# A change to a kernel

A Trainium2 kernel in Tile. Each change is traced through the code before it is run; then its result is given, and at the end why.

## The inputs

From the reference program:

~~~python
D_MODEL = 2048
BATCH = 1
SEQ = 256
DEPTH = 1
N_META = 16
EPS = 1e-6
GDN_QK_HEADS = 16
GDN_V_HEADS = 32
GDN_HEAD_DIM = 128
GDN_CONV = 4
GDN_CHUNK = 64
ATT_HEADS = 16
ATT_KV_HEADS = 2
ATT_HEAD_DIM = 128
IDX_HEADS = 16
IDX_HEAD_DIM = 128
TOPK_MAX = 256
Q_BLOCK = 128
NEG = -1e30
ROPE_THETA = 500000.0
ROPE_FRACTION = 4
D_FF = 3 * D_MODEL
FFN_CONV = 3
GDN_QK_W = GDN_QK_HEADS * GDN_HEAD_DIM
GDN_V_W = GDN_V_HEADS * GDN_HEAD_DIM
GDN_CONV_W = 2 * GDN_QK_W + GDN_V_W
ATT_Q_W = ATT_HEADS * ATT_HEAD_DIM
ATT_KV_W = ATT_KV_HEADS * ATT_HEAD_DIM
IDX_Q_W = IDX_HEADS * IDX_HEAD_DIM
IN_SPLITS = (GDN_QK_W, GDN_QK_W, GDN_V_W,
             GDN_V_W, GDN_V_HEADS, GDN_V_HEADS,
             ATT_Q_W, ATT_KV_W, ATT_KV_W,
             IDX_Q_W, IDX_HEAD_DIM, IDX_HEADS,
             D_MODEL, D_MODEL)
D_IN = sum(IN_SPLITS)
kernel_name = 'hybrid_gdn_dsa_gated_block'
_drawn_inputs = setup_inputs
def setup_inputs(seed: int = 0) -> dict:
    key = jax.random.key(seed)
    ks = jax.random.split(key, 18)
    f32 = jnp.float32
    def nrm(k, shape, scale):
        return jax.random.normal(k, shape, f32) * scale
    def gain(k, shape):
        return 1.0 + 0.05 * jax.random.normal(k, shape, f32)
    last_tap = (jnp.arange(FFN_CONV) == FFN_CONV - 1).astype(f32)[:, None]
    return {
        'x': nrm(ks[0], (BATCH, SEQ, D_MODEL), 1.0),
        'meta_tokens': nrm(ks[1], (N_META, D_MODEL), 1.0),
        'mix_pre_g': gain(ks[2], (DEPTH, D_MODEL)),
        'w_in': nrm(ks[3], (DEPTH, D_MODEL, D_IN), D_MODEL ** -0.5),
        'gdn_conv_w': nrm(ks[4], (DEPTH, GDN_CONV, GDN_CONV_W), GDN_CONV ** -0.5),
        'gdn_a_log': jnp.log(jax.random.uniform(ks[5], (DEPTH, GDN_V_HEADS), f32, 1.0, 16.0)),
        'gdn_dt_bias': nrm(ks[6], (DEPTH, GDN_V_HEADS), 0.1),
        'gdn_norm_g': gain(ks[7], (DEPTH, GDN_HEAD_DIM)),
        'w_branch_gdn': nrm(ks[8], (DEPTH, GDN_V_W, D_MODEL), GDN_V_W ** -0.5),
        'w_branch_att': nrm(ks[9], (DEPTH, ATT_Q_W, D_MODEL), ATT_Q_W ** -0.5),
        'w_out': nrm(ks[10], (DEPTH, D_MODEL, D_MODEL), D_MODEL ** -0.5),
        'mix_post_g': gain(ks[11], (DEPTH, D_MODEL)),
        'ffn_pre_g': gain(ks[12], (DEPTH, D_MODEL)),
        'w_up': nrm(ks[13], (DEPTH, D_MODEL, 2 * D_FF), D_MODEL ** -0.5),
        'ffn_conv_w': nrm(ks[14], (DEPTH, FFN_CONV, 2 * D_FF), 0.3) + last_tap,
        'ffn_conv_b': nrm(ks[15], (DEPTH, 2 * D_FF), 0.02),
        'w_down': nrm(ks[16], (DEPTH, D_FF, D_MODEL), D_FF ** -0.5),
        'ffn_post_g': gain(ks[17], (DEPTH, D_MODEL)),
    }
def setup_inputs(seed=0):
    import zlib
    import numpy as np
    out = dict(_drawn_inputs(seed))
    spreads = {}
    factors = {'gdn_dt_bias': 3.502, 'ffn_conv_b': 3.934}
    for name, (base, spread) in spreads.items():
        noise = np.random.default_rng([zlib.crc32(name.encode()), seed]).standard_normal(out[name].shape)
        drawn = base * np.exp(spread * noise) if base else spread * noise
        out[name] = __import__('jax').numpy.asarray(drawn.astype(out[name].dtype))
    for name, factor in factors.items():
        out[name] = (out[name] * factor).astype(out[name].dtype)
    return out
~~~

## The kernel

This version passes the check below. Parts that the changes do not touch are left out, as marked.

~~~python
import math
from contextlib import ExitStack
import numpy as np
import concourse.bass as bass
from concourse import mybir
F = mybir.dt.float32
FR = mybir.dt.float32r
AF = mybir.ActivationFunctionType
OP = mybir.AluOpType
AX = mybir.AxisListType
P = 128
L = 272
Q0 = 14
NQ = L - Q0
D = 2048
KT = D // P
DH = 128
NEG = -1e30
TAKEN = -3.0e38
FIRST = 3.0e38
TOPK = min(256, L // 4)
LNEXP = "natural_log_exp_and_others"
_C = dict(gq=0, gk=2048, gv=4096, gz=8192, gb=12288, ga=12320, aq=12352, ak=14400, av=14656,
          iq=14912, ik=16960, iw=17088, gate_gdn=17104, gate_att=19152)
def _w_in_units():
    a = [("misc", 0), ("ik", 0), ("ak", 0), ("ak", 1), ("av", 0), ("av", 1)]
    a += [("iq", h) for h in range(16)] + [("aq", h) for h in range(16)]
    kq = lambda lo: [(n, h) for h in range(lo, lo + 8) for n in ("gk", "gq")]
    vz = lambda lo: [(n, h + e) for h in range(lo, lo + 16, 2) for n in ("gv", "gz") for e in (0, 1)]
    gates = [(n, c) for n in ("gate_att", "gate_gdn") for c in range(16)]
    return a + kq(0) + gates[:10] + vz(0) + kq(8) + gates[10:22] + vz(16) + gates[22:]
W_IN = _w_in_units()
def _ffn_units():
    a = []
    for t in range(3):
        for i in range(16):
            a += [("ug", 16 * t + i), ("uv", 16 * t + i)]
            if t and i == 1:
                a += [("down", (t - 1, c)) for c in range(16)]
    return a + [("down", (2, c)) for c in range(16)]
UNITS = W_IN + [("batt", c) for c in range(16)] + [("bgdn", (c, h)) for c in range(16) for h in range(2)]
UNITS += [("wout", c) for c in range(16)] + _ffn_units()
GROUPS = {0: 3, UNITS.index(("batt", 0)): 2, UNITS.index(("wout", 0)): 2, UNITS.index(("ug", 0)): 2}
_K, _nk = {}, 0
for _n, _w in (("ident", 128), ("suf", 128), ("bd", 128), ("bd16", 8), ("rc", L), ("rs", L), ("sp", 16), ("lnd", 1)):
    _K[_n] = slice(_nk, _nk + _w)
    _nk += _w
_M, _nm = {}, 0
for _n, _w in (("mix_pre", 16), ("mix_post", 16), ("ffn_pre", 16), ("ffn_post", 16), ("gconv", 256),
# ... lines 50 to 70 left out
class Stream:
    RAW, HI, LO = 3, 5, 4
    def __init__(self, tc, ctx, w):
# ... lines 74 to 80 left out
        self.raw = ctx.enter_context(tc.tile_pool(name="wraw", bufs=self.RAW))
        self.hi_p = ctx.enter_context(tc.tile_pool(name="whi", bufs=self.HI))
        self.lo_p = ctx.enter_context(tc.tile_pool(name="wlo", bufs=self.LO))
        self.t, self.h, self.p = {}, {}, {}
        self.loaded = self.rounded = self.made = 0
    def load(self, upto):
        while self.loaded < min(upto, len(UNITS)):
            u = self.loaded
            self.t[u] = self.raw.tile([P, KT, P], F, name="wraw", tag="wraw")
            self.nc.sync.dma_start(out=self.t[u], in_=self.w[u])
            self.loaded += 1
    def load_rows(self, u, a, b):
        if not a:
            self.t[u] = self.raw.tile([P, KT, P], F, name="wraw", tag="wraw")
            self.loaded += 1
        self.nc.sync.dma_start(out=self.t[u][:, a:b, :], in_=self.w[u, :, a:b, :])
    def split_rows(self, s, a, b):
        if not a:
            self.p[s] = [p.tile([P, 8, P], FR, name=n, tag=n) for p, n in ((self.hi_p, "whi"), (self.lo_p, "wlo"))]
            self.rounded += 1
            self.made += 1
        hi, lo = (t[:, a:b, :] for t in self.p[s])
        src = self.part(s)[:, a:b, :]
        self.nc.scalar.activation(hi, src, AF.Copy)
        self.nc.vector.tensor_tensor(out=lo, in0=src, in1=hi.bitcast(F), op=OP.subtract)
    def part(self, s):
        u, h = self.order[s]
        return self.t[u][:, 8 * h:8 * h + 8, :]
    def round(self, upto):
        while self.rounded < min(upto, self.n):
            s = self.rounded
            self.h[s] = self.hi_p.tile([P, 8, P], FR, name="whi", tag="whi")
            self.nc.scalar.activation(self.h[s], self.part(s), AF.Copy)
            self.rounded += 1
    def rest(self, upto):
        while self.made < min(upto, self.n):
            s = self.made
            hi = self.h.pop(s)
            lo = self.lo_p.tile([P, 8, P], FR, name="wlo", tag="wlo")
            self.nc.vector.tensor_tensor(out=lo, in0=self.part(s), in1=hi.bitcast(F), op=OP.subtract)
            self.p[s] = (hi, lo)
            u, h = self.order[s]
            self.made += 1
            if h:
                del self.t[u]
                self.load(self.loaded + 1)
    def at(self, s):
        self.round(s + self.HI)
        self.rest(s + self.LO)
EV, PE = 0, 1
class Background:
    def __init__(self, most):
        self.q, self.most = [], most
    def add(self, g, phase=EV, post=False):
        self.q.append([g, phase, post])
    def tick(self, phase):
        n = 0
        for e in list(self.q):
            n += not e[2]
            if e[1] == phase and (e[2] or n <= self.most):
                try:
                    e[1] = next(e[0])
                except StopIteration:
                    self.q.remove(e)
    def flush(self):
        while any(e[2] for e in self.q):
            for e in [e for e in self.q if e[2]]:
                try:
                    e[1] = next(e[0])
                except StopIteration:
                    self.q.remove(e)
    def drain(self):
        while self.q:
            self.tick(EV)
            self.tick(PE)
def build(tc, x, w, cst, prm, out):
    nc = tc.nc
    with ExitStack() as ctx:
        ctx.enter_context(tc.manual_schedule())
        pool = lambda c, n, b, **k: c.enter_context(tc.tile_pool(name=n, bufs=b, **k))
        const = pool(ctx, "const", 1)
        dram = pool(ctx, "dram", 1, space=bass.MemoryType.DRAM)
        psg = pool(ctx, "psg", 3, space=bass.MemoryType.PSUM)
        psb = pool(ctx, "psb", 5, space=bass.MemoryType.PSUM)
        S = Stream(tc, ctx, w)
        rows = pool(ctx, "rows", 58)
        def R(name, dt=F):
            return rows.tile([P, L], dt, name=name, tag="r")
        def BP(name="bp"):
            return psb.tile([P, 512], F, name=name, tag="bp")
        def MM(o, l, r, start=True, stop=True):
            nc.tensor.matmul(o, lhsT=l, rhs=r, start=start, stop=stop)
        def TT(o, a, b, op, eng=None):
            (eng or nc.vector).tensor_tensor(out=o, in0=a, in1=b, op=op)
        def STT(o, a, s, b, op0, op1):
            nc.vector.scalar_tensor_tensor(out=o, in0=a, scalar=s, in1=b, op0=op0, op1=op1)
        def TS(o, a, s1, s2, op0, op1=None, eng=None):
            e = eng or nc.vector
            if op1 is None:
                e.tensor_scalar(out=o, in0=a, scalar1=s1, scalar2=None, op0=op0)
            else:
                e.tensor_scalar(out=o, in0=a, scalar1=s1, scalar2=s2, op0=op0, op1=op1)
        def ACT(o, a, f=AF.Copy, **k):
            nc.scalar.activation(o, a, f, **k)
        def split_row(hi, lo, src, g=None):
            if g is None:
                ACT(hi, src)
                TT(lo, src, hi.bitcast(F), OP.subtract)
            else:
                ACT(hi, src, scale=g)
                STT(lo, src, g, hi.bitcast(F), OP.mult, OP.subtract)
        kc = const.tile([P, _nk], F, name="kc")
        pm = const.tile([P, _nm], F, name="pm")
        K = lambda n: kc[:, _K[n]]
        M = lambda n: pm[:, _M[n]]
        ident = K("ident")
        g0 = const.tile([P, KT], F, name="g0")
        ones = const.tile([P, P], F, name="ones")
        nc.vector.memset(ones, 1.0)
        eps = const.tile([P, 1], F, name="eps")
        nc.vector.memset(eps, 1e-6)
        ones_r = const.tile([P, P], FR, name="oner")
        nc.scalar.preload_act_table_set(LNEXP)
        ACT(ones_r, ones)
        start = ExitStack()
        sp_ = pool(start, "start", 1)
        xa = sp_.tile([P, KT, L], F, name="xa")
        nc.scalar.dma_start(out=g0, in_=prm[:, _M["mix_pre"]])
        def load_x(a, b):
            nc.sync.dma_start(out=xa[:, a:b, :], in_=x[:, a:b, :])
        load_x(0, 2)
        for q in range(2):
            for u in range(3):
                S.load_rows(u, 4 * q, 4 * q + 4)
            load_x(2 + 2 * q, 4 + 4 * q)
        load_x(8, 12)
        load_x(12, 16)
        for u in range(3):
            S.load_rows(u, 8, 16)
        S.load(S.RAW)
        nc.sync.dma_start(out=kc, in_=cst)
        nc.sync.dma_start(out=pm, in_=prm)
        def total(acc, c, sq, eng, first=None):
            if c == 0 if first is None else first:
                eng.tensor_copy(out=acc, in_=sq)
            else:
                TT(acc, acc, sq, OP.add, eng)
        def split(s, n):
            hi, lo = R("sqh", FR), R("sql", FR)
            ACT(hi[:, :n], s[:, :n])
            TT(lo[:, :n], s[:, :n], hi[:, :n].bitcast(F), OP.subtract)
            return hi[:, :n], lo[:, :n]
        def sums(p, parts):
            for i, a in enumerate(parts):
                MM(p, ones_r, a, start=i == 0, stop=i == 1)
        def rstd(o, parts, n, N):
            p = BP()
            for i, ss in enumerate(parts):
                MM(p[:, :N], ones, ss[:, :N], start=i == 0, stop=i == len(parts) - 1)
            ACT(o, p[:, :N], AF.Ln, scale=1.0 / n, bias=eps)
            ACT(o, o, AF.Exp, scale=-0.5)
        xh, xl = [], []
        for k in range(KT):
            h, l = R("xh", FR), R("xl", FR)
            split_row(h, l, xa[:, k, :], g0[:, k:k + 1])
            if k in (1, 3):
                for v in range(3):
                    S.split_rows(v, 2 * k - 2, 2 * k + 2)
            xh.append(h)
            xl.append(l)
        S.round(5)
        S.rest(4)
        r0, ssb, odd = R("r0"), R("ssb"), []
        for k in range(KT):
            sq = R("sq")
            ACT(sq, xa[:, k, :], AF.Square)
            if k % 2:
                odd.append(sq)
            else:
                total(ssb, k, sq, nc.gpsimd)
        del sq
        start.close()
        bg = Background(5)
        done = set()
        free = {}
        def until(*what):
            while not done.issuperset(what):
                yield EV
        def take(**n):
            while any(free.get(k, 0) >= v for k, v in n.items()):
                yield EV
            for k in n:
                free[k] = free.get(k, 0) + 1
        def give(*ks):
            for k in ks:
                free[k] -= 1
        step = [0]
        def gemm(post, hi, lo, t0, n, acc=None, first=True, last=True, m=P, mid=None):
            p = acc if acc is not None else psg.tile([P, 512], F, name="acc", tag="acc")
            for h in range(2):
                s = step[0]
                bg.tick(EV)
                S.at(s)
                wh, wl = S.p.pop(s)
                for k in range(8):
                    a, b = hi[8 * h + k][:, t0:t0 + n], lo[8 * h + k][:, t0:t0 + n]
                    MM(p[:m, :n], wh[:, k, :m], a, start=first and h + k == 0, stop=False)
                    MM(p[:m, :n], wh[:, k, :m], b, start=False, stop=False)
                    MM(p[:m, :n], wl[:, k, :m], a, start=False, stop=last and h == 1 and k == 7)
                step[0] += 1
                bg.tick(PE)
                del a, b
                if mid and not h:
                    mid()
            if post is not None:
                bg.add(post(p), EV, True)
            return p
        def gemms(posts, hi, lo, t0, n, ms=(P, P)):
            ps = [psg.tile([P, 512], F, name="acc", tag="acc") for _ in ms]
            every = range(len(ms))
            for h, turn in [(0, every)] + ([(1, every)] if len(ms) == 2 else [(1, [g]) for g in every]):
                bg.tick(EV)
                S.at(step[0])
                ws = [(*S.p.pop(step[0] + j), ps[g], ms[g]) for j, g in enumerate(turn)]
                for k in range(8):
                    a, b = hi[8 * h + k][:, t0:t0 + n], lo[8 * h + k][:, t0:t0 + n]
                    for wh, wl, p, m in ws:
                        MM(p[:m, :n], wh[:, k, :m], a, start=h + k == 0, stop=False)
                        MM(p[:m, :n], wl[:, k, :m], a, start=False, stop=False)
                    for wh, wl, p, m in ws:
                        MM(p[:m, :n], wh[:, k, :m], b, start=False, stop=h == 1 and k == 7)
                step[0] += len(turn)
                del ws, wh, wl
                S.at(step[0] - 1)
                bg.tick(PE)
            for f, p in zip(posts or (), ps):
                bg.add(f(p), EV, True)
            return ps
        spill = dict(
            ao=dram.tile([16, P, NQ], F, name="s_ao"), ga=dram.tile([16, P, NQ], F, name="s_ga"),
            gg=dram.tile([16, P, NQ], F, name="s_gg"), o=dram.tile([32, P, NQ], F, name="s_o"),
        )
        g_dram = dram.tile([32, L], F, name="g_dram")
        b_dram = dram.tile([32, L], F, name="b_dram")
        gp_dram = dram.tile([2, 16, 256], F, name="gp_dram")
        bp_dram = dram.tile([2, 16, 256], F, name="bp_dram")
# ... lines 327 to 333 left out
        tok = const.tile([P, 2, 32], F, name="btok")
        ntok = const.tile([P, 2, 32], F, name="nbtok")
        ng = const.tile([P, 3, 32], F, name="ng")
        iwt = const.tile([P, 2, 16], F, name="iwt")
        gtok = aw.tile([P, 32], F, name="gtok")
        def post_misc(p):
            s32, s64 = slice(0, 32), slice(32, 64)
            a, e = R("sa"), R("se")
            ea = aw.tile([P, 1], F, name="ea")
            onesr = R("onesr")
            nc.gpsimd.memset(onesr[s64, :144], 1.0)
            t = R("sm")
            TT(t[0:80], p[0:80, :L], r0[0:80], OP.mult)
            p = t
            ACT(mrow[s32], p[s32, :L], AF.Exp, scale=-1.0)
# ... lines 349 to 357 left out
            for a0, a1 in ((0, 128), (128, L)):
                nc.vector.tensor_tensor_scan(out=grow[s64, a0:a1], data0=onesr[s64, :a1 - a0],
                                             data1=mrow[s64, a0:a1], initial=0.0, op0=OP.mult, op1=OP.add)
            nc.sync.dma_start(out=g_dram, in_=grow[s64])
            for d in range(2):
                nc.sync.dma_start(out=gp_dram[d], in_=grow[32 + d:64:2, 0:256])
            TS(mrow[s32], mrow[s32], 1.0, None, OP.add)
            nc.vector.reciprocal(out=mrow[s32], in_=mrow[s32])
            nc.sync.dma_start(out=b_dram, in_=mrow[s32])
            for d in range(2):
                nc.sync.dma_start(out=bp_dram[d], in_=mrow[d:32:2, 0:256])
            bg.add(gen_misc(), PE)
        def gen_misc():
            p = BP()
            for i, a0 in enumerate((0, 128)):
                nc.tensor.transpose(p[:, 80 * i:80 * i + 80], mrow[0:80, a0:a0 + 128], ident[0:80, 0:80])
            q = p[:, 240:]
            for i, a0 in enumerate((16, 144)):
                nc.tensor.transpose(q[:, 80 * i:80 * i + 80], mrow[0:80, a0:a0 + 128], ident[0:80, 0:80])
            for i, a0 in enumerate((0, 128)):
                nc.tensor.transpose(q[:, 160 + 32 * i:192 + 32 * i], grow[32:64, a0:a0 + 128], ident[32:64, 32:64])
            yield EV
            pv = p[:, :160].rearrange("p (t c) -> p t c", t=2)
            ACT(tok, pv[:, :, 0:32])
            ACT(ntok, pv[:, :, 0:32], scale=-1.0)
            ACT(gtok, p[:, 32:64])
            ACT(iwt, q[:, :160].rearrange("p (t c) -> p t c", t=2)[:, :, 64:80])
            ACT(ng[:, 0, :], q[:, 160:192], scale=-1.0)
            ACT(ng[:, 2, :], q[:, 192:224], scale=-1.0)
            yield PE
            r = BP()
            MM(r[:, :32], K("suf"), gtok)
            yield EV
            ACT(ng[:, 1, :], r[:, :32])
            done.add("misc")
        swap = list(range(16, 32)) + list(range(16))
        def rope(dst, p, t0, n):
            sl = slice(0, 32)
            t1 = aw.tile([32, L], F, name="ro1", tag="ro1", bufs=3)
            t2 = aw.tile([32, L], F, name="ro2", tag="ro2", bufs=3)
            TT(dst[:, :n], p[:, :n], r0[:, t0:t0 + n], OP.mult)
            nc.vector.stream_shuffle(out=t2[:, :n], in_=dst[sl, :n], mask=swap)
            TT(t1[:, :n], dst[sl, :n], K("rc")[sl, t0:t0 + n], OP.mult, nc.gpsimd)
            yield EV
            TT(t2[:, :n], t2[:, :n], K("rs")[sl, t0:t0 + n], OP.mult, nc.gpsimd)
            TT(dst[sl, :n], t1[:, :n], t2[:, :n], OP.add, nc.gpsimd)
        vt = aw.tile([P, 2, 2, P], F, name="vt")
        vm = aw.tile([P, 2, P], F, name="vm")
        nc.gpsimd.memset(vm, 0.0)
        qsp = aw.tile([P, 16, 2], F, name="qsp")
        kr, aqr = {}, {}
        score = aw.tile([P, 424], F, name="score")
        SA, SB = slice(0, 144), slice(148, 420)
        nc.vector.memset(score[:, 144:148], FIRST)
        nc.vector.memset(score[:, 420:424], FIRST)
        madd = aw.tile([P, 416], F, name="madd")
        def post_k(name):
            def f(p):
                kr[name] = R("kr" + name)
                yield from rope(kr[name], p, 0, L)
                done.add(name)
            return f
        def post_av(g):
            def f(p):
                r = R("avr")
                TT(r, p[:, :L], r0, OP.mult)
                def gen():
                    t = BP()
                    for i, a0 in enumerate((16, 144, 0)):
                        nc.tensor.transpose(t[:, 128 * i:128 * i + 128], r[:, a0:a0 + 128], ident)
                    yield EV
                    ACT(vt[:, g], t[:, :256].rearrange("p (t c) -> p t c", t=2))
                    ACT(vm[:16, g], t[:16, 256:384])
                    done.add(("av", g))
                bg.add(gen(), PE)
                return
                yield
            return f
        def post_iq(h):
            def f(p):
                r = R("iqr")
                yield from rope(r, p, 16, 256)
                def gen():
                    yield from until("misc", "ik")
                    yield PE
                    q = BP()
                    MM(q[:, 0:144], r[:, 0:128], kr["ik"][:, 0:144])
                    MM(q[:, 144:416], r[:, 128:256], kr["ik"][:, 0:272])
                    yield EV
                    t = aw.tile([P, 416], F, name="relu", tag="s_a", bufs=3)
                    ACT(t, q[:, :416], AF.Relu)
                    yield EV
                    for i, (sl, a0, a1) in enumerate(((SA, 0, 144), (SB, 144, 416))):
                        c = iwt[:, i, h:h + 1]
                        if h == 0:
                            TS(score[:, sl], t[:, a0:a1], c, None, OP.mult)
                        else:
                            STT(score[:, sl], t[:, a0:a1], c, score[:, sl], OP.mult, OP.add)
                    if h == 15:
                        bg.add(gen_topk())
                bg.add(gen())
            return f
        def gen_topk():
# ... lines 461 to 464 left out
            m8 = aw.tile([P, 2, 8], F, name="m8")
# ... lines 466 to 477 left out
        psp = aw.tile([16, 2, 16], F, name="psp")
        ptsp = aw.tile([P, 2, 16], F, name="ptsp")
        nc.gpsimd.memset(ptsp, 0.0)
        def post_aq(h):
            def f(p):
                r = aqr[h] = R("aqr")
                yield from rope(r, p, Q0, NQ)
                nc.gpsimd.tensor_copy(out=qsp[:, h, :], in_=r[:, 0:2])
                if h == 15:
                    bg.add(gen_first())
                    for hh in range(16):
                        bg.add(gen_att(hh))
            return f
        SC = DH ** -0.5
        def gen_first():
# ... lines 493 to 497 left out
            s = aw.tile([16, 2, 16], F, name="s_f")
            m = aw.tile([16, 4], F, name="m_f")
# ... lines 500 to 517 left out
        def gen_att(h):
# ... lines 519 to 528 left out
            s = aw.tile([P, 416], F, name="s_a", tag="s_a", bufs=3)
            mx = aw.tile([P, 4], F, name="mx", tag="mx", bufs=3)
# ... lines 531 to 547 left out
            pt = aw.tile([P, 384], F, name="pt", tag="pt", bufs=3)
# ... lines 549 to 555 left out
            pt3 = aw.tile([P, NQ], F, name="pt3", tag="pt3", bufs=3)
# ... lines 557 to 568 left out
        ckk = inv.tile([P, 8, 2, 32], F, name="ckk")
        kq3 = inv.tile([P, 8, 2, 16], F, name="kq3")
        ktl = inv.tile([P, 2, 8, 16], F, name="ktl")
        kk_dram = dram.tile([8, 2, 4, 32, 32], F, name="kk_dram")
        k3_dram = dram.tile([8, 16, 16], F, name="k3_dram")
        t_dram = [dram.tile([16, 2, 4, 32, 32], F, name=f"t_dram{b}") for b in range(2)]
        u_dram = [dram.tile([16, 2, 4, 32, 32], F, name=f"u_dram{b}") for b in range(2)]
        q3_dram = dram.tile([8, 16, 16], F, name="q3_dram")
        w3_dram = [dram.tile([16, 16, 16], F, name=f"w3_dram{b}") for b in range(2)]
        wq_dram = [dram.tile([16, 16, 16], F, name=f"wq_dram{b}") for b in range(2)]
# ... lines 579 to 582 left out
        def conv4(dst, p, c, n, off):
            wv = M("gconv")
            t = lambda j: wv[:, 4 * c + j:4 * c + j + 1]
            y, a0 = R("cv"), L - n - off
            TT(y[:, :n + off], p[:, :n + off], r0[:, a0:], OP.mult)
            ACT(dst[:, :n], y[:, off:off + n], scale=t(3))
            yield EV
            for s in range(1, 4):
                a = max(0, s - off)
                STT(dst[:, a:n], y[:, a + off - s:n + off - s], t(3 - s), dst[:, a:n], OP.mult, OP.add)
        def post_gk(h):
            def f(p):
                raw["k", h] = R("kraw")
                yield from conv4(raw["k", h], p, 16 + h, L, 0)
            return f
        def post_gq(h):
            def f(p):
                raw["q", h] = R("qraw")
                yield from conv4(raw["q", h], p, h, NQ, 4)
                if h % 2:
                    yield EV
                    for hh in (h - 1, h):
                        ACT(raw["k", hh], raw["k", hh], AF.Silu)
                        ACT(raw["q", hh][:, :NQ], raw["q", hh][:, :NQ], AF.Silu)
                    nc.scalar.preload_act_table_set(LNEXP)
                    for hh in (h - 1, h):
                        bg.add(gen_kq(hh))
                    if h % 8 == 7:
                        bg.add(gen_inv(h // 8))
            return f
        def gen_kq(h):
# ... lines 614 to 634 left out
            kq[h] = kqp.tile([P, 2, 416], F, name="kq", tag="kq")
# ... lines 636 to 659 left out
        def gen_inv(b):
            hs = slice(16 * b, 16 * b + 16)
            lm = inv.tile([P, 32, 32], F, name="lm", tag="lm")
            pr = inv.tile([P, 32, 32], F, name="pr", tag="pr")
            tm = inv.tile([P, 32, 32], F, name="tm", tag="tm")
            gb = inv.tile([P, 32], F, name="gb", tag="gb")
            nb = inv.tile([P, 32], F, name="nb", tag="nb")
            l3, p3, x3, q3 = (R(n)[:16, :256].rearrange("p (a b) -> p a b", a=16) for n in ("l3", "p3", "x3", "q3"))
            g3 = inv.tile([16, 2, 17], F, name="g3", tag="g3")
# ... lines 669 to 673 left out
            w3[b] = const.tile([P, 16, 16], F, name=f"w3_{b}")
# ... lines 675 to 696 left out
            ei = inv.tile([16, 16], F, name="ei", tag="ei")
# ... lines 698 to 762 left out
            qs[b] = const.tile([P, 2, 8, 2, 16], F, name=f"qs_{b}")
# ... lines 764 to 770 left out
        def open_heads():
            gw.append(pool(heads, "gw", 1))
        def W(name, shape, bufs):
            return gw[0].tile(shape, F, name=name, tag=name, bufs=bufs)
        def post_gv(h):
            def f(p):
                raw["v", h] = R("vraw")
                yield from conv4(raw["v", h], p, 32 + h, L, 0)
            return f
        def post_gz(h):
            def f(p):
                raw["z", h] = R("zraw")
                TT(raw["z", h][:, :NQ], p[:, :NQ], r0[:, Q0:], OP.mult)
                if h % 2:
                    yield EV
                    for hh in (h - 1, h):
                        ACT(raw["v", hh], raw["v", hh], AF.Silu)
                        ACT(raw["z", hh][:, :NQ], raw["z", hh][:, :NQ], AF.Silu)
                    nc.scalar.preload_act_table_set(LNEXP)
                    bg.add(gen_pair(h - 1))
            return f
        def gen_pair(h):
            b, e2 = h // 16, h % 16 // 2
            hs = slice(h, h + 2)
            yield from until(("inv", b))
            yield from take(early=1)
            v, z, c = [raw.pop(("v", h + e)) for e in range(2)], [raw.pop(("z", h + e)) for e in range(2)], kq[h // 2]
            by = lambda t, i: t[:, i, hs][:, :, None]
            g = [R("grow_h") for _ in range(2)]
            for e in range(2):
                gsrc = g_dram[h + e:h + e + 1, :]
                nc.sync.dma_start(out=g[e], in_=bass.AP(tensor=gsrc.tensor, offset=gsrc.offset, ap=[[0, P], [1, L]]))
            cu = W("cu", [P, 2, 2, 2, 32], 1)
            for i, s in enumerate((u_dram[b], t_dram[b])):
                for e in range(2):
                    nc.sync.dma_start(out=cu[:, i, e], in_=s[8 * e + e2].rearrange("t b j i -> (b j) t i"))
            for _ in range(3 if e2 < 1 else 1):
                yield EV
            yield from take(late=2)
            dc = W("dc", [P, 2, 416], 1)
            for e in range(2):
                for i, (a0, n, c0) in enumerate(((0, 128, 0), (128, 144, 128), (128, 144, 272))):
                    TS(dc[:, e, c0:c0 + n], g[e][:, a0:a0 + n], ng[:, i, h + e:h + e + 1], 0.0, OP.add, OP.min, nc.gpsimd)
            del g
            yield EV
            ACT(dc, dc, AF.Exp)
            u = W("u", [P, 2, 2, P], 2)
            sh = [P, 4, 4, 32]
            TT(u.rearrange("p e t (n c) -> p (e t) n c", n=4),
               cu[:, 0].rearrange("p e t c -> p (e t) c")[:, :, None, :].to_broadcast(sh),
               K("bd").rearrange("p (n c) -> p n c", n=4)[:, None, :, :].to_broadcast(sh), OP.mult, nc.gpsimd)
            yield PE
            t, t3 = BP(), BP()
            for e in range(2):
                for i in range(2):
                    nc.tensor.transpose(t[:, 256 * e + 128 * i:256 * e + 128 * i + 128], v[e][:, 128 * i:128 * i + 128], ident)
                nc.tensor.transpose(t3[:, 128 * e:128 * e + 128], v[e][:, 144:272], ident)
            del v
            yield EV
            for c0 in (0, 272):
# ... lines 831 to 837 left out
            yield EV
            yield EV
            nn, na = W("nn", [P, 2, 416], 2), W("na", [P, 2, 402], 2)
            TT(nn, c[:, 0:1, :].to_broadcast([P, 2, 416]), dc, OP.mult)
            TT(na, c[:, 1:2, 14:].to_broadcast([P, 2, 402]), dc[:, :, 14:], OP.mult, nc.gpsimd)
            sec = lambda e, i: nn[:, e, 272 * i:272 * i + 128]
            blocks = [(slice(a, a + 32), slice(a + 32, a + 64)) for a in (0, 64)]
            four = lambda p, r: p[r, :128].rearrange("p (e t c) -> p e t c", e=2, t=2)
            yield PE
            p = BP()
            for e in range(2):
                for i in range(2):
                    for sa, sb in blocks:
# ... lines 851 to 857 left out
            for i in range(2):
                nc.gpsimd.memset(nn[64:128, :, 272 * i + 64:272 * i + 128], 0.0)
            yield PE
            p = BP()
            for e in range(2):
                for i in range(2):
# ... lines 864 to 936 left out
        def post_gate(name):
            def at(c):
                def f(p):
                    r = R("gate")
                    TT(r[:, :NQ], p[:, :NQ], r0[:, Q0:], OP.mult)
                    nc.sync.dma_start(out=spill[name][c], in_=r[:, :NQ])
                    return
                    yield
                return f
            return at
        pools2 = []
        def R2(name, dt=F):
            return pools2[0].tile([P, L], dt, name=name, tag="r2")
        def reload(src, r=None):
            t = (r or R)("back")
            nc.sync.dma_start(out=t[:, :NQ], in_=src)
            return t
        posts = dict(ak=lambda g: post_k(f"ak{g}"), av=post_av,
                     iq=post_iq, aq=post_aq, gk=post_gk, gq=post_gq, gv=post_gv, gz=post_gz,
                     gate_att=post_gate("ga"), gate_gdn=post_gate("gg"))
        span = dict(iq=(16, 256), aq=(Q0, NQ), gq=(Q0 - 4, NQ + 4), gz=(Q0, NQ), gate_att=(Q0, NQ), gate_gdn=(Q0, NQ))
        first = gemms(None, xh, xl, 0, L, ms=(80, P, P))
        for k in range(8):
            total(r0, k, odd[k], nc.vector)
        del odd
        first += [gemm(None, xh, xl, 0, L, acc=BP())]
        rstd(r0, [r0, ssb], D, L)
        for f, p in zip((post_misc, post_k("ik"), post_k("ak0"), post_k("ak1")), first):
            bg.add(f(p), EV, True)
        del first, p
        for name, c in W_IN[4:]:
            if not gw and done.issuperset(("att", h) for h in range(16)):
                att.close()
                open_heads()
            t0, n = span.get(name, (0, L))
            if (name, c) == W_IN[-3]:
                back = [reload(spill["ao"][k]) for k in range(8)]
            if (name, c) == W_IN[-1]:
                break
            gemm(posts[name](c), xh, xl, t0, n)
        assert gw
        ah, al = [], []
        def split_att(h):
            for k in range(8 * h, 8 * h + 8):
                xh[k] = xl[k] = None
                h_, l_ = R("ah", FR), R("al", FR)
                split_row(h_[:, :NQ], l_[:, :NQ], back.pop(0)[:, :NQ])
                ah.append(h_)
                al.append(l_)
        def mid():
            split_att(0)
            back.extend(reload(spill["ao"][k]) for k in range(8, 16))
        gemm(posts[name](c), xh, xl, t0, n, mid=mid)
        split_att(1)
        bg.flush()
        oh, ol = [None] * 32, [None] * 32
        def gen_osplit():
            t = {}
            for k in range(0, 36, 2):
                for j in (k, k + 1):
                    if j < 32:
                        t[j] = reload(spill["o"][j])
                for j in (k - 4, k - 3):
                    if j >= 0:
                        h_, l_ = oh[j], ol[j] = (R2 if j < 32 else R)("oh", FR), (R2 if j < 32 else R)("ol", FR)
                        split_row(h_[:, :NQ], l_[:, :NQ], t.pop(j)[:, :NQ])
                yield EV
        gates = {}
        cols = [(n, c) for n in ("ga", "gg") for c in range(16)]
        def gate_load(i):
            for n, c in cols[i:i + 4]:
                gates[n, c] = reload(spill[n][c])
        def gate_make(i):
            for n, c in cols[i:i + 4]:
                r = gates[n, c]
                ACT(r[:, :NQ], r[:, :NQ], AF.Sigmoid)
            nc.scalar.preload_act_table_set(LNEXP)
        def gate_ahead(i):
            if i % 4 == 2:
                gate_load(i + 2)
            if i % 4 == 0:
                gate_make(i)
        mg, mh, ml = {}, [], []
        def post_batt(c):
            def f(p):
                mg[c] = R("mg")
                TT(mg[c][:, :NQ], p[:, :NQ], gates.pop(("ga", c))[:, :NQ], OP.mult)
                return
                yield
            return f
        def post_bgdn(c):
            def f(p):
                t, m = gates.pop(("gg", c)), mg.pop(c)
                TT(t[:, :NQ], p[:, :NQ], t[:, :NQ], OP.mult)
                TT(m[:, :NQ], m[:, :NQ], t[:, :NQ], OP.add)
                h_, l_ = R("mh", FR), R("ml", FR)
                mh.append(h_)
                ml.append(l_)
                yield EV
                ACT(h_[:, :NQ], m[:, :NQ])
                yield EV
                TT(l_[:, :NQ], m[:, :NQ], h_[:, :NQ].bitcast(F), OP.subtract)
            return f
        gate_load(0)
        gemms([post_batt(c) for c in range(2)], ah, al, 0, NQ)
# ... lines 1042 to 1064 left out
            def f(p):
                m, s = R2("m"), R2("sq")
                ACT(s[:, :NQ], p[:, :NQ], AF.Square)
                ACT(m[:, :NQ], p[:, :NQ], scale=M("mix_post")[:, c:c + 1])
                if c == 15:
                    sums_m.append(s)
                else:
                    total(ssm[:, :NQ], c, s[:, :NQ], nc.vector if c > 12 else nc.gpsimd)
                mrows.append(m)
                return
                yield
            return f
        bg.flush()
        gemms([post_wout(c) for c in range(2)], mh, ml, 0, NQ)
# ... lines 1079 to 1086 left out
        def mixed(k):
            m = mrows[k]
            TT(m[:, :NQ], m[:, :NQ], ssm[:, :NQ], OP.mult, nc.gpsimd if k > 2 else nc.vector)
            TT(h2[k][:, :NQ], m[:, :NQ], h2[k][:, :NQ], OP.add)
# ... lines 1091 to 1098 left out
        first = gemms(None, uh, ul, 0, NQ)
# ... lines 1100 to 1107 left out
        NS = 256
        def post_up(name, c):
            def f(p):
                j = c + (0 if name == "ug" else 48)
                t, y = R("t_up"), R("y_up")
                cw = lambda i: M("fconv")[:, 3 * j + i:3 * j + i + 1]
                TT(t[:, :NQ], p[:, :NQ], ss2[:, :NQ], OP.mult)
                TS(y[:, :NS], t[:, 2:258], cw(2), M("fb")[:, j:j + 1], OP.mult, OP.add)
                STT(y[:, :NS], t[:, 1:257], cw(1), y[:, :NS], OP.mult, OP.add)
                STT(y[:, :NS], t[:, 0:256], cw(0), y[:, :NS], OP.mult, OP.add)
                yield EV
                if name == "ug":
                    ACT(y[:, :NS], y[:, :NS], AF.Silu)
                    half[c] = y
                else:
                    g = half.pop(c)
                    TT(y[:, :NS], y[:, :NS], g[:, :NS], OP.mult)
                    yield EV
                    h_, l_ = acth[c], actl[c] = R2("acth", FR), R2("actl", FR)
                    ACT(h_[:, :NS], y[:, :NS])
                    yield EV
                    TT(l_[:, :NS], y[:, :NS], h_[:, :NS].bitcast(F), OP.subtract)
            return f
        acc = {}
# ... lines 1132 to 1134 left out
            def f(p):
                if t == 0:
                    acc[c] = (R2 if c > 1 else R)("acc")
                    ACT(acc[c][:, :NS], p[:, :NS])
                else:
                    TT(acc[c][:, :NS], p[:, :NS], acc[c][:, :NS], OP.add)
                if t == 2:
                    s = R("sq3")
                    ACT(s[:, :NS], acc[c][:, :NS], AF.Square)
                    ACT(acc[c][:, :NS], acc[c][:, :NS], scale=M("ffn_post")[:, c:c + 1])
                    if c == 15:
                        sums_3.append(s)
                    else:
                        total(ss3[:, :NS], c, s[:, :NS], nc.vector if c > 12 else nc.gpsimd)
                return
                yield
# ... lines 1151 to 1170 left out
        def scaled(c, e):
            TT(acc[c][:, :NS], acc[c][:, :NS], ss3[:, :NS], OP.mult, e)
        def added(c, e):
            TT(acc[c][:, :NS], acc[c][:, :NS], h2[c][:, 2:258], OP.add, e)
            (nc.scalar if c % 2 else nc.sync).dma_start(out=out[c], in_=acc[c][:, :NS])
# ... lines 1176 to 1181 left out
_INS = ["x", "w", "cst", "prm"]
def _pack(i):
    f = lambda n: np.ascontiguousarray(np.asarray(i[n]))
    h = np.concatenate([f("meta_tokens"), f("x")[0]], axis=0)
    x = np.ascontiguousarray(h.T.reshape(KT, P, L).transpose(1, 0, 2))
    w_in = f("w_in")[0]
    mats = dict(batt=f("w_branch_att")[0], bgdn=f("w_branch_gdn")[0], wout=f("w_out")[0], up=f("w_up")[0],
                down=f("w_down")[0])
    w = np.zeros((len(UNITS), P, KT, P), np.float32)
    def put(u, m):
        w[u, :, :, :m.shape[1]] = m.reshape(KT, P, m.shape[1]).transpose(1, 0, 2)
    for u, (n, c) in enumerate(UNITS):
        if n == "misc":
            put(u, np.concatenate([w_in[:, _C["gb"]:_C["gb"] + 64], w_in[:, _C["iw"]:_C["iw"] + 16]], axis=1))
# ... lines 1196 to 1199 left out
        elif n == "down":
            put(u, mats[n][D * c[0]:D * c[0] + D, P * c[1]:P * c[1] + P])
        elif n in ("ug", "uv"):
            o = P * c + (0 if n == "ug" else 3 * D)
            put(u, mats["up"][:, o:o + P])
        else:
            put(u, mats[n][:, P * c:P * c + P])
    prm = np.zeros((P, _nm), np.float32)
    cols = lambda a: a.reshape(-1, P).T
    for n, s in (("mix_pre", "mix_pre_g"), ("mix_post", "mix_post_g"), ("ffn_pre", "ffn_pre_g"),
                 ("ffn_post", "ffn_post_g"), ("fb", "ffn_conv_b"), ("gn", "gdn_norm_g")):
        prm[:, _M[n]] = cols(f(s)[0])
    for n, s in (("gconv", "gdn_conv_w"), ("fconv", "ffn_conv_w")):
        a = f(s)[0]
        prm[:, _M[n]] = a.T.reshape(-1, P, a.shape[0]).transpose(1, 0, 2).reshape(P, -1)
    prm[32:64, _M["dt"]] = f("gdn_dt_bias")[0][:, None]
    prm[32:64, _M["alog"]] = f("gdn_a_log")[0][:, None]
    return dict(x=x, w=w, cst=_constants(), prm=prm)
def kernel(**inputs):
    import concourse.bacc as _bacc
    import concourse.tile as _tile
    from concourse.bass_utils import run_bass_kernel_spmd as _run
    arrays = _pack(inputs)
    nc = _bacc.Bacc("TRN2", target_bir_lowering=False, num_devices=1)
    args = [nc.dram_tensor(f"in_{n}_dram", arrays[n].shape, F, kind="ExternalInput").ap() for n in _INS]
    out = nc.dram_tensor("out_0_dram", (KT, P, 256), F, kind="ExternalOutput").ap()
# ... lines 1226 to 1228 left out
    got = r.results[0]["out_0_dram"]
    return np.ascontiguousarray(got.reshape(D, 256).T)[None]
~~~

## The check

Each version is built for the chip and then run in the instruction-level simulator with its race detector on. The run must end, and the outputs must be finite and agree with the reference within bounds. A version can fail by a data race, a semaphore race, a deadlock, NaN or inf, wrong values, a read of memory that it has not written, or a refusal by the build. The simulator fills memory that was never written with NaN and refuses most reads of bytes that still belong to an earlier tile. Tile gives a tile its slot at its first write; tiles of one tag take their slots in the order in which the code first writes them, while other ready work may be reordered; a deadlock over slots is found when the kernel is built.

## Change 1, to the kernel above

~~~diff
--- before.py
+++ after.py
@@ -40,7 +40,8 @@
     return a + [("down", (2, c)) for c in range(16)]
 UNITS = W_IN + [("batt", c) for c in range(16)] + [("bgdn", (c, h)) for c in range(16) for h in range(2)]
 UNITS += [("wout", c) for c in range(16)] + _ffn_units()
-GROUPS = {0: 3, UNITS.index(("batt", 0)): 2, UNITS.index(("wout", 0)): 2, UNITS.index(("ug", 0)): 2}
+GROUPS = {UNITS.index(("batt", 0)): 2, UNITS.index(("wout", 0)): 2, UNITS.index(("ug", 0)): 2}
+ROWS_N = 6
 _K, _nk = {}, 0
 for _n, _w in (("ident", 128), ("suf", 128), ("bd", 128), ("bd16", 8), ("rc", L), ("rs", L), ("sp", 16), ("lnd", 1)):
     _K[_n] = slice(_nk, _nk + _w)
@@ -208,16 +209,21 @@
         nc.scalar.dma_start(out=g0, in_=prm[:, _M["mix_pre"]])
         def load_x(a, b):
             nc.sync.dma_start(out=xa[:, a:b, :], in_=x[:, a:b, :])
-        load_x(0, 2)
-        for q in range(2):
-            for u in range(3):
-                S.load_rows(u, 4 * q, 4 * q + 4)
-            load_x(2 + 2 * q, 4 + 4 * q)
-        load_x(8, 12)
+        load_x(0, 1)
+        S.load_rows(0, 0, 4)
+        S.load_rows(0, 4, 8)
+        load_x(1, 2)
+        S.load_rows(0, 8, 16)
+        load_x(2, 4)
+        S.load_rows(1, 0, 8)
+        load_x(4, 6)
+        S.load_rows(1, 8, 16)
+        load_x(6, 8)
+        S.load_rows(2, 0, 8)
+        load_x(8, 10)
+        S.load_rows(2, 8, 16)
+        load_x(10, 12)
         load_x(12, 16)
-        for u in range(3):
-            S.load_rows(u, 8, 16)
-        S.load(S.RAW)
         nc.sync.dma_start(out=kc, in_=cst)
         nc.sync.dma_start(out=pm, in_=prm)
         def total(acc, c, sq, eng, first=None):
@@ -239,27 +245,6 @@
                 MM(p[:, :N], ones, ss[:, :N], start=i == 0, stop=i == len(parts) - 1)
             ACT(o, p[:, :N], AF.Ln, scale=1.0 / n, bias=eps)
             ACT(o, o, AF.Exp, scale=-0.5)
-        xh, xl = [], []
-        for k in range(KT):
-            h, l = R("xh", FR), R("xl", FR)
-            split_row(h, l, xa[:, k, :], g0[:, k:k + 1])
-            if k in (1, 3):
-                for v in range(3):
-                    S.split_rows(v, 2 * k - 2, 2 * k + 2)
-            xh.append(h)
-            xl.append(l)
-        S.round(5)
-        S.rest(4)
-        r0, ssb, odd = R("r0"), R("ssb"), []
-        for k in range(KT):
-            sq = R("sq")
-            ACT(sq, xa[:, k, :], AF.Square)
-            if k % 2:
-                odd.append(sq)
-            else:
-                total(ssb, k, sq, nc.gpsimd)
-        del sq
-        start.close()
         bg = Background(5)
         done = set()
         free = {}
@@ -316,6 +301,54 @@
             for f, p in zip(posts or (), ps):
                 bg.add(f(p), EV, True)
             return ps
+        def gemms_by_rows(ps, hi, lo, n, before, after, ahead=None):
+            g = len(ps)
+            for j in range(2 * g):
+                bg.tick(EV)
+                before((8 * j + 23) // g)
+                if ahead is None:
+                    S.at(step[0])
+                else:
+                    S.round(step[0] + ahead + 1)
+                    S.rest(step[0] + ahead + 1)
+                wh, wl = S.p.pop(step[0])
+                for k in range(8 * j // g, (8 * j + 7) // g + 1):
+                    run = [i for i in range(8) if (8 * j + i) // g == k]
+                    for i in run:
+                        p = ps[(8 * j + i) % g][:, :n]
+                        MM(p, wh[:, i], hi[k][:, :n], start=k == 0, stop=False)
+                        MM(p, wl[:, i], hi[k][:, :n], start=False, stop=False)
+                    for i in run:
+                        MM(ps[(8 * j + i) % g][:, :n], wh[:, i], lo[k][:, :n], start=False, stop=k == KT - 1)
+                step[0] += 1
+                del wh, wl
+                bg.tick(PE)
+                after(8 * j // g)
+        xh, xl = [], []
+        r0 = R("r0")
+        squared_x = [0]
+        def x_made(upto):
+            while len(xh) <= min(upto, KT - 1):
+                k, h, l = len(xh), R("xh", FR), R("xl", FR)
+                split_row(h, l, xa[:, k, :], g0[:, k:k + 1])
+                xh.append(h)
+                xl.append(l)
+        def x_summed(upto):
+            while squared_x[0] <= min(upto, KT - 1):
+                k, sq = squared_x[0], R("sq")
+                ACT(sq, xa[:, k, :], AF.Square)
+                total(r0, k, sq, nc.vector)
+                squared_x[0] += 1
+        x_made(0)
+        S.split_rows(0, 0, 4)
+        S.split_rows(0, 4, 8)
+        x_made(1)
+        S.round(2)
+        S.rest(2)
+        first = [psg.tile([P, 512], F, name="acc", tag="acc") for _ in range(3)] + [BP() for _ in range(3)]
+        gemms_by_rows(first, xh, xl, L, x_made, x_summed, ahead=2)
+        x_summed(KT)
+        start.close()
         spill = dict(
             ao=dram.tile([16, P, NQ], F, name="s_ao"), ga=dram.tile([16, P, NQ], F, name="s_ga"),
             gg=dram.tile([16, P, NQ], F, name="s_gg"), o=dram.tile([32, P, NQ], F, name="s_o"),
@@ -366,8 +399,10 @@
             nc.sync.dma_start(out=b_dram, in_=mrow[s32])
             for d in range(2):
                 nc.sync.dma_start(out=bp_dram[d], in_=mrow[d:32:2, 0:256])
-            bg.add(gen_misc(), PE)
+            bg.add(gen_misc())
         def gen_misc():
+            yield EV
+            yield PE
             p = BP()
             for i, a0 in enumerate((0, 128)):
                 nc.tensor.transpose(p[:, 80 * i:80 * i + 80], mrow[0:80, a0:a0 + 128], ident[0:80, 0:80])
@@ -804,7 +839,7 @@
             for i, s in enumerate((u_dram[b], t_dram[b])):
                 for e in range(2):
                     nc.sync.dma_start(out=cu[:, i, e], in_=s[8 * e + e2].rearrange("t b j i -> (b j) t i"))
-            for _ in range(3 if e2 < 1 else 1):
+            for _ in range(4 if e2 < 1 else 1):
                 yield EV
             yield from take(late=2)
             dc = W("dc", [P, 2, 416], 1)
@@ -841,6 +876,7 @@
             TT(nn, c[:, 0:1, :].to_broadcast([P, 2, 416]), dc, OP.mult)
             TT(na, c[:, 1:2, 14:].to_broadcast([P, 2, 402]), dc[:, :, 14:], OP.mult, nc.gpsimd)
             sec = lambda e, i: nn[:, e, 272 * i:272 * i + 128]
+            yield EV
             blocks = [(slice(a, a + 32), slice(a + 32, a + 64)) for a in (0, 64)]
             four = lambda p, r: p[r, :128].rearrange("p (e t c) -> p e t c", e=2, t=2)
             yield PE
@@ -955,16 +991,11 @@
                      iq=post_iq, aq=post_aq, gk=post_gk, gq=post_gq, gv=post_gv, gz=post_gz,
                      gate_att=post_gate("ga"), gate_gdn=post_gate("gg"))
         span = dict(iq=(16, 256), aq=(Q0, NQ), gq=(Q0 - 4, NQ + 4), gz=(Q0, NQ), gate_att=(Q0, NQ), gate_gdn=(Q0, NQ))
-        first = gemms(None, xh, xl, 0, L, ms=(80, P, P))
-        for k in range(8):
-            total(r0, k, odd[k], nc.vector)
-        del odd
-        first += [gemm(None, xh, xl, 0, L, acc=BP())]
-        rstd(r0, [r0, ssb], D, L)
-        for f, p in zip((post_misc, post_k("ik"), post_k("ak0"), post_k("ak1")), first):
+        first += [gemm(None, xh, xl, *span["iq"], acc=BP(), mid=lambda: rstd(r0, [r0], D, L))]
+        for f, p in zip([post_misc, post_k("ik")] + [posts[n](c) for n, c in W_IN[2:]], first):
             bg.add(f(p), EV, True)
         del first, p
-        for name, c in W_IN[4:]:
+        for name, c in W_IN[ROWS_N + 1:]:
             if not gw and done.issuperset(("att", h) for h in range(16)):
                 att.close()
                 open_heads()
@@ -994,6 +1025,8 @@
             t = {}
             for k in range(0, 36, 2):
                 for j in (k, k + 1):
+                    if j % 4 == 3:
+                        yield EV
                     if j < 32:
                         t[j] = reload(spill["o"][j])
                 for j in (k - 4, k - 3):
@@ -1204,6 +1237,9 @@
             put(u, mats["up"][:, o:o + P])
         else:
             put(u, mats[n][:, P * c:P * c + P])
+    g = ROWS_N
+    rows = w[:g].transpose(1, 2, 0, 3)
+    w[:g] = rows.reshape(P, g, KT, P).transpose(1, 0, 2, 3)
     prm = np.zeros((P, _nm), np.float32)
     cols = lambda a: a.reshape(-1, P).T
     for n, s in (("mix_pre", "mix_pre_g"), ("mix_post", "mix_post_g"), ("ffn_pre", "ffn_pre_g"),
~~~

### Trace

1. Hunks in order.
- `GROUPS` loses key 0; `ROWS_N = 6`. This touches the order of half-units in `Stream`.
- Start-up DMAs: `xa` in eight pieces, units 0 to 2 by rows, and `S.load(S.RAW)` dropped.
- The old x split, the squares and `start.close()` go, with `ssb` and `odd`.
- New `gemms_by_rows`, `x_made`, `x_summed`: three `acc` banks, three `bp` banks, tags whi, wlo, r.
- `gen_misc` is added at EV with two leading yields.
- `gen_pair`: 4 yields in place of 3 for `e2 < 1`, and one more `yield EV` after `na`.
- The first gemm group becomes one `gemm` for iq 0, with `rstd` as `mid`; the loop starts at `W_IN[7:]`.
- `gen_osplit`: an extra yield when `j % 4 == 3`.
- `_pack`: units 0 to 5 are repacked.

2. Packing against consumption. `w[:g].transpose(1, 2, 0, 3)` is (P, 16, 6, P); the reshape to (P, 6, 16, P) puts block (k, u) at flat 6k+u, so packed unit = flat//16 and slot = flat%16. The reshape merges axes whose strides do not merge, so it copies before `w[:g] =` overwrites. The kernel uses flat 8j+i with k = flat//6 and bank = flat%6.
- j=0: flats 0..5 are k=0 on banks 0..5; 6 and 7 are k=1 on banks 0 and 1.
- j=1: flats 8..11 are k=1 on banks 2..5; 12..15 are k=2 on banks 0..3.
- j=11: flats 88, 89 are k=14 on banks 4, 5; 90..95 are k=15 on all six.

Each pair appears once. The arithmetic agrees.

3. Accumulation flags. Can one bank's start clear another's sum? Each tile is `[P, 512]` fp32, 2 KiB, one bank. `start=k == 0` stands only on the `wh`×`hi` product, which comes first for each bank; `wl`×`hi` and `wh`×`lo` add. The Trainium skill's PSUM page confines the clear to the bank written, so six open groups in six banks do not disturb each other. Unit misc is now 128 columns wide, but `np.zeros` gives zeros in columns 80..127, and `post_misc` reads `p[0:80]`.

4. Coverage of `xa`: 0-1, 1-2, 2-4, 4-6, 6-8, 8-10, 10-12, 12-16 is complete. `x_made((8*j+23)//6)` gives 3, 5, 6, 7, 9 for j=0..4, and 18 clipped to 15 at j=11; the need is (8j+7)//6 = 1, 2, 3, 5, 6, and 15 at the end. Every `hi[k]` exists before use. `x_summed` reaches 14 at j=11, and `x_summed(KT)` adds row 15. Row 0 takes the `tensor_copy` branch of `total`, so `r0` is written before its first add.

5. Stream bookkeeping. The order lines in `__init__` are left out; the printed use with a missing key elsewhere (single units consumed as h=0 then h=1 by `gemm`) implies (0,0), (0,1), (1,0), and so on. `load_rows` counts at a=0 only, so `loaded` is 3, equal to `RAW`. `split_rows(0, 0, 4)` sets `rounded` and `made` to 1; the call for 4..8 completes the tile. `S.round(2)` and `S.rest(2)` make half 1, delete `t[0]` and load unit 3, whose slot waits for those reads.
- j=0: made up to 3, halves 0, 1, 2 live: 3 of 5 hi and 3 of 4 lo.
- j=1: half 3 is added; 1, 2, 3 live.
- j=4: half 6 is (3,0), and `t[3]` was loaded by `rest(2)`.
- j=11: made is 14.

6. Handover to `gemm`: `S.at(12)` rounds to 17, so halves 12..16 fill five hi slots, and rests to 16, so 12..15 fill four lo slots. Half 16 is unit 8; half 13, (6,1), already loaded unit 9, so `t` holds 7, 8, 9. The counts fit exactly.

7. Is there a queue cycle at start? Half 5 in whi waits for the matmuls of j=0, which need only rows 0 and 1 and half 0, all earlier on ScalarE and VectorE. Unit 3's DMA waits for half 1, while all x pieces stand ahead of it on sync. No cycle.

8. PSUM slots. `first` holds 3 psg and 3 psb; iq 0 takes the fourth psb and `rstd` the fifth: 5 of 5, and `rstd` drops its own on return. At the next gemm `bg.tick(EV)` runs all posts before the first matmul. The `TT` into `t` is the last read of `post_misc`'s bank, which frees one psg slot for that gemm. `post_av` finishes and frees two psb; its two `gen` bodies take two at the PE tick. At the next EV tick the ropes finish. `gen_misc` reaches its transposes two ticks later.

9. `rstd` in place: does a post read `r0` before it is ready? `mid` runs after half 0 of iq 0, after `x_summed(KT)`, and the posts are added afterwards. The single part gets start and stop both true. Its matmul writes another bank than the open iq 0 group. Span (16, 256) matches `rope(r, p, 16, 256)`, and the zip pairs seven tiles with misc, ik, ak0, ak1, av0, av1, iq0; the loop continues at iq 1. Making the surplus closures executes nothing.

10. Pools. `start.close()` now follows every read of `xa` and precedes the later pools; none opens between. Rows: 32 for xh/xl plus `r0` and a passing square, fewer than before.

11. `gen_pair` yields. The counters `early` and `late` still gate the single `cu` and the double `nn`, `na`. The extra EV tick holds v, z rows and shifts which generators hold a bank together. Whether 58 rows and 5 psb banks still suffice depends on left-out lines of `gen_pair`, `gen_kq` and `gen_inv`; nothing printed shows an overrun. `done` of misc comes later, but iq bodies wait with `until`.

12. `gen_osplit`: yields rise from 18 to 27. The extra one falls between two reloads; `t[j]` is still written before `t.pop(j)` four rows later. All sixteen batt units offer about 2+28 = 30 EV ticks if consumed as the printed first pair suggests, which just covers 28 resumes. The lines that add it and first use `oh` are left out, so this margin stays open.

13. Weighing. Packing, flags, stream slots and PSUM counts all close with numbers. The riskiest new access is `hi[k]`/`wh[:, i]` in `gemms_by_rows`, closed by `before((8 * j + 23) // g)` and the matching reshape in `_pack`. What remains is slot or tick pressure from the added yields, which would show as a deadlock or a build error. The forecast is a pass.

Verdict before the run: it passes the check (chance of passing: 73 in 100).

### Result

The version deadlocked.

~~~text
DeadlockException: Deadlock detected!
Tile wraw_760 (needed by I-761, InstDMACopy from kernel.py::91) is waiting for a slot of tag 'wraw' (without tag= or offset=, a tile's tag is its name) of pool 'wraw' (bufs=3); all of that tag's slots are held by wraw_495, wraw_562, wraw_655.
Tile ro1_751 (needed by I-755, InstTensorTensor from kernel.py::175) is waiting for a slot of tag 'ro1' (without tag= or offset=, a tile's tag is its name) of pool 'attw' (bufs=3); all of that tag's slots are held by ro1_729, ro1_735, ro1_741.
Tile ro2_752 (needed by I-754, InstStreamShuffle from kernel.py::434) is waiting for a slot of tag 'ro2' (without tag= or offset=, a tile's tag is its name) of pool 'attw' (bufs=3); all of that tag's slots are held by ro2_730, ro2_736, ro2_742.
If the tiles on a line above must be live at the same time, raise bufs= for their tag or give some of them another tag.
  line 1262, in kernel: with _tile.TileContext(nc) as tc:
~~~

## Trying a fix

The `ro1` and `ro2` lines name the fault. After the row group, the `zip` adds seven posts at EV; four run `rope`: ik, ak0, ak1 and, new in this change, iq 0. `Background.tick` resumes every post once, so `ro1_729`, `ro1_735`, `ro1_741` and `ro2_730`, `ro2_736`, `ro2_742` fill `bufs=3` before `ro1_751` and `ro2_752` are asked for. Their releases need the code after `yield EV`, one EV tick later. The manual schedule leaves the fourth rope in front. `wraw_760` follows: it is unit 11, and its slot needs unit 8's subtraction in `rest`, queued on VectorE behind that rope. This repair starts iq 0's rope after the first three finish. Delaying one post needs no SBUF, unlike `bufs=4`, whose pool total rests on left-out lines. Later printed groups hold no ropes.

~~~diff
--- before.py
+++ after.py
@@ -993,6 +993,10 @@
         span = dict(iq=(16, 256), aq=(Q0, NQ), gq=(Q0 - 4, NQ + 4), gz=(Q0, NQ), gate_att=(Q0, NQ), gate_gdn=(Q0, NQ))
         first += [gemm(None, xh, xl, *span["iq"], acc=BP(), mid=lambda: rstd(r0, [r0], D, L))]
-        for f, p in zip([post_misc, post_k("ik")] + [posts[n](c) for n, c in W_IN[2:]], first):
+        def held(g):
+            yield EV
+            yield from g
+        for f, p in zip([post_misc, post_k("ik")] + [posts[n](c) for n, c in W_IN[2:]], first[:ROWS_N]):
             bg.add(f(p), EV, True)
+        bg.add(held(post_iq(0)(first[ROWS_N])), EV, True)
         del first, p
         for name, c in W_IN[ROWS_N + 1:]:
~~~

At the second EV tick ik, ak0 and ak1 stand ahead of iq 0 and finish, so at most three ropes are open. The iq 0 bank lives one tick longer: with the two `post_av` bodies that makes three of five `bp` banks. The iq 0 body still precedes iq 1's. The risk is a later slot deadlock from the added yields in `gen_pair` or from left-out lines, hidden until now. Chance of passing: 77 in 100.

The patched version deadlocked.

~~~text
DeadlockException: Deadlock detected!
Tile sq_h_9269 (needed by I-9270, InstActivation from kernel.py::185) is waiting for a slot of tag 'r' of pool 'rows' (bufs=58); all of that tag's slots are held by cv_9204, kqs_9123, kqs_9124, kqs_9127, kqs_9128, kraw_8665, kraw_8884, kraw_9080, o_h_9264, qraw_8764, qraw_8996, qraw_9203, r0_115, sq_h_9265, sqh_9191, sqh_9199, sql_9192, sql_9200, vraw_8260, vraw_8340, xh_116, xh_126, xh_142, xh_146, xh_181, xh_185, xh_222, xh_257, xh_297, xh_301, xh_336, xh_373, xh_411, xh_415, xh_452, xh_487, xl_117, xl_127, xl_143, xl_147, xl_182, xl_186, xl_223, xl_258, xl_298, xl_302, xl_337, xl_374, xl_41 [cut]
Tile wraw_9360 (needed by I-9361, InstDMACopy from kernel.py::91) is waiting for a slot of tag 'wraw' (without tag= or offset=, a tile's tag is its name) of pool 'wraw' (bufs=3); all of that tag's slots are held by wraw_9004, wraw_9088, wraw_9211.
[cut]
~~~

### A second try, on top of the first

The first cause held: the `ro1` and `ro2` lines are gone, and a fault they hid now shows. All 58 `r` slots are held when `sq_h_9269` asks, in a scope with `o_h_9264` and `sq_h_9265`, likely the tail of `gen_pair`. Its `vraw_8260` and `vraw_8340` precede `kraw_8665`, so that backlog reaches the second key group. There `qraw_9203` and `cv_9204` are held; `conv4` keeps `cv` over its `yield EV`, and the older pair likely stands before its second half. The list is cut. The change adds `yield EV` after `na`, and a fourth wait at `e2 < 1`, which `take(early=1)` and `take(late=2)` can pass on to later pairs. Both lines move this demand against the unit order, and the version before the change fits with neither. This repair restores that phase; more row slots would rest on unprinted SBUF totals. `wraw_9360` likely follows.

~~~diff
--- before.py
+++ after.py
@@ -840,5 +840,5 @@
                 for e in range(2):
                     nc.sync.dma_start(out=cu[:, i, e], in_=s[8 * e + e2].rearrange("t b j i -> (b j) t i"))
-            for _ in range(4 if e2 < 1 else 1):
+            for _ in range(3 if e2 < 1 else 1):
                 yield EV
             yield from take(late=2)
@@ -877,5 +877,4 @@
             TT(na, c[:, 1:2, 14:].to_broadcast([P, 2, 402]), dc[:, :, 14:], OP.mult, nc.gpsimd)
             sec = lambda e, i: nn[:, e, 272 * i:272 * i + 128]
-            yield EV
             blocks = [(slice(a, a + 32), slice(a + 32, a + 64)) for a in (0, 64)]
             four = lambda p, r: p[r, :128].rearrange("p (e t c) -> p e t c", e=2, t=2)
~~~

The pairs return to the tick distances of the passing version, whose units after iq 0 come in the same order, and `ssb` no longer exists beside `r0`. So the row demand here should fit 58. The six-bank row group stays. The remaining risk is `gen_osplit`: its added yields keep `back` rows later beside 32 `ah` and `al` rows and growing `mg`; a count near 55 fits, but its start is left out. Chance of passing: 77 in 100.

The patched version passed the check.

The runs confirm both deadlocks gone in the check; the patched version was not run on a chip. The delay of iq 0 cures the rope deadlock for one tick of overlap. For the `r` rows the patch gives up both `gen_pair` waits of the change; they were removed together, so neither removal is proven needed alone. The second try guessed at left-out lines. More `r` slots would be another place, if SBUF has room.

## Why change 1 failed

A tile waits until a slot of its tag is given back, and under `tc.manual_schedule()` a release issued later on the same queue cannot come first. `post=True` lifts the cap in `tick`. Before the change three ropes were queued together, exactly `bufs=3`.

The second fault follows the same slot rule over many units. The 58 `r` slots are shared by overlapping generators, and an added `yield` changes which of them hold rows together, so a pool that was large enough before can run out. The passing kernel kept one alignment of the pairs with the key units. Restoring it, with the units in the same order, removed the deadlock, which bears out that the waits in `gen_pair` were at fault. Which of the two was needed, and which row would have been freed in time, the runs do not show.

On a chip. The build stops while the instructions are being ordered, so no program exists and nothing reaches a chip.

The trace in hindsight. Step 8 missed the first fault. It says "`bg.tick(EV)` runs all posts before the first matmul" and "At the next EV tick the ropes finish", the two facts needed, but it counted only psg and psb. Step 9 listed the seven tiles without counting which of their posts call `rope`. The printed lines settle it: `post_k` and `post_iq` both do.

Step 11 came close to the second fault. It said that the extra tick "holds v, z rows" and asked whether 58 rows still suffice, but step 10 had counted rows only at the start, and the forecast took "nothing printed shows an overrun" as leave to pass. For a pair's own v rows its remark fits only the fourth wait: at the yield after `na` the pair has already run `del v`. The left-out lines kept that count open.

The `gen_osplit` yield is untouched in the patched version, so the margin doubted in step 12 was no fault in the simulator. The stream counts of steps 5 and 6 recount correctly.

To carry over. When a change queues more post generators for the same tick, count for every tag written before their first `yield` how many tiles are live at once, and compare that with its `bufs`, SBUF temporaries as well as PSUM tiles. Do the same for a shared pool when a `yield` is added to a long generator: it shifts which generators hold tiles together. If the releasing operations are issued later on the same in-order queue, or wait through another queue for something that is, one tile too many is a deadlock.
